# A change to a kernel

A Trainium2 kernel in raw Bass. Each change is traced through the code before it is run; then its result is given, and at the end why.

## The inputs

From the reference program:

~~~python
D_MODEL = 1024
BATCH = 1
SEQ = 512
DEPTH = 2
N_EVEN = (DEPTH + 1) // 2
N_ODD = DEPTH // 2
A_HEADS = 8
A_HEAD_DIM = 64
IDX_HEADS = 4
IDX_DIM = 64
TOPK_MAX = 256
Q_BLOCK = 128
B_HEADS = 4
B_DK = 64
B_DV = 128
GLA_RANK = 16
GLA_TAU = 16.0
GLA_CHUNK = 64
C_WIDTH = D_MODEL
CONV_WIDTH = 31
REL_BUCKETS = 32
REL_MAX_EXACT = 16
REL_MAX_DIST = 128
EPS = 1e-6
A_W = A_HEADS * A_HEAD_DIM
B_KW = B_HEADS * B_DK
B_VW = B_HEADS * B_DV
EVEN_SPLIT = [A_W, A_W, A_W, A_W,
              IDX_HEADS * IDX_DIM, IDX_DIM, IDX_HEADS,
              B_KW, B_KW, B_VW, B_VW, GLA_RANK]
EVEN_COLS = int(sum(EVEN_SPLIT))
ODD_SPLIT = [C_WIDTH, C_WIDTH, C_WIDTH]
ODD_COLS = int(sum(ODD_SPLIT))
MIX_W = A_W + B_VW
kernel_name = "hybrid_dsa_gla_conformer_block"
_drawn_inputs = setup_inputs
def setup_inputs(seed: int = 0) -> dict:
    key = jax.random.key(seed)
    ks = jax.random.split(key, 20)
    f32 = jnp.float32
    nrm = lambda k, shape, s: jax.random.normal(k, shape, f32) * s
    return {
        "x": nrm(ks[0], (BATCH, SEQ, D_MODEL), 1.0),
        "rel_bias": nrm(ks[1], (REL_BUCKETS, A_HEADS), 0.5),
        "norm_even": 1.0 + nrm(ks[2], (N_EVEN, D_MODEL), 0.02),
        "w_in_even": nrm(ks[3], (N_EVEN, D_MODEL, EVEN_COLS), D_MODEL ** -0.5),
        "w_gla_lr": nrm(ks[4], (N_EVEN, GLA_RANK, B_KW), GLA_RANK ** -0.5),
        "b_gla_lr": nrm(ks[5], (N_EVEN, B_KW), 0.1),
        "gla_norm": 1.0 + nrm(ks[6], (N_EVEN, B_DV), 0.02),
        "w_out_even": nrm(ks[7], (N_EVEN, MIX_W, D_MODEL), MIX_W ** -0.5),
        "norm_odd": 1.0 + nrm(ks[8], (N_ODD, D_MODEL), 0.02),
        "w_in_odd": nrm(ks[9], (N_ODD, D_MODEL, ODD_COLS), D_MODEL ** -0.5),
        "conv_w": nrm(ks[10], (N_ODD, CONV_WIDTH, C_WIDTH), CONV_WIDTH ** -0.5),
        "conv_b": nrm(ks[11], (N_ODD, C_WIDTH), 0.02),
        "conv_ln_g": 1.0 + nrm(ks[12], (N_ODD, C_WIDTH), 0.02),
        "conv_ln_b": nrm(ks[13], (N_ODD, C_WIDTH), 0.02),
        "w_out_odd": nrm(ks[14], (N_ODD, C_WIDTH, D_MODEL), C_WIDTH ** -0.5),
        "norm_f": 1.0 + nrm(ks[15], (D_MODEL,), 0.02),
    }
def setup_inputs(seed=0):
    import zlib
    import numpy as np
    out = dict(_drawn_inputs(seed))
    spreads = {}
    factors = {'norm_even': 2.949,
     'b_gla_lr': 2.97,
     'gla_norm': 6.568,
     'norm_odd': 6.336,
     'conv_b': 4.409,
     'conv_ln_g': 7.643,
     'conv_ln_b': 8.0,
     'norm_f': 2.864}
    for name, (base, spread) in spreads.items():
        noise = np.random.default_rng([zlib.crc32(name.encode()), seed]).standard_normal(out[name].shape)
        drawn = base * np.exp(spread * noise) if base else spread * noise
        out[name] = __import__('jax').numpy.asarray(drawn.astype(out[name].dtype))
    for name, factor in factors.items():
        out[name] = (out[name] * factor).astype(out[name].dtype)
    return out
~~~

## The kernel

This version passes the check below. Parts that the changes do not touch are left out, as marked.

~~~python
from contextlib import ExitStack
import concourse.bass as bass
from concourse import mybir
F32 = mybir.dt.float32
F32R = mybir.dt.float32r
BF16 = mybir.dt.bfloat16
I32 = mybir.dt.int32
U8 = mybir.dt.uint8
ALU = mybir.AluOpType
ACT = mybir.ActivationFunctionType
AX = mybir.AxisListType
P = 128
D = 1024
S = 512
KC = D // P
TB = S // P
HALF = S // 2
EPS = 1e-6
AH, AD = 8, 64
IH, ID = 4, 64
BH, DK, DV = 4, 64, 128
CH, NCHUNK = 64, 8
# ... lines 23 to 73 left out
def hybrid_trunk(nc, x, rel_bias, norm_even, w_in_even, w_gla_lr, b_gla_lr, gla_norm, w_out_even,
# ... lines 75 to 78 left out
    S_VB, S_QA, S_KA, S_VA, S_GB, S_GA, S_OE, S_ODD, S_OO = 4, 6, 8, 10, 12, 14, 16, 23, 35
    FIRST, evac_by = {}, []
    CHUNK, GATE = {}, {}
    BEGINS = [j for j, slot in enumerate(SLOTS) if slot[0] == "b" and (j < S_OE) == (j % 2 == 0)]
    for j, (kind, ks, pieces) in enumerate(SLOTS):
        if kind == "a":
            FIRST[j] = len(evac_by)
            if S_ODD <= j < S_OO:
                c0 = pieces[0][2]
                if c0 < D:
                    CHUNK[j] = c0 // P
                    evac_by += ["val", "act"]
                else:
                    GATE[j] = (c0 - 2 * D) // P
# ... lines 93 to 95 left out
        elif j in BEGINS:
            FIRST[j] = FIRST[j + 1] = len(evac_by)
            evac_by += ["residual" if j >= S_OE else "act"] * TB
    def evacs_through(g, who):
        return sum(1 for e in evac_by[:g + 1] if e == who)
# ... lines 101 to 106 left out
    with ctx:
# ... lines 108 to 126 left out
        r_vb = sb("r_vb", [P, 2048])
# ... lines 128 to 131 left out
        ident = sb("ident", [P, P])
# ... lines 133 to 167 left out
        va = r_va[:].rearrange("p (t d) -> p t d", t=TB)
        vb = r_vb[:].rearrange("p (t d) -> p t d", t=TB)
# ... lines 170 to 172 left out
        gate_a = r_qkb[:].rearrange("p (t d) -> p t d", t=TB)
        gate_b = vb
# ... lines 175 to 187 left out
        iota_i = r_vb[:, 0:128].bitcast(I32)
        iota_p = r_vb[:, 128:256].bitcast(I32)
        ixor = r_vb[:, 256:384].bitcast(I32)
        ixor_up = r_vb[:, 384:512].bitcast(I32)
        ishift = r_vb[:, 512:576].bitcast(I32)
        ixor_chunk = r_vb[:, 576:640].bitcast(I32)
        bias_by_dist = r_vb[0:AH, 1024:1664]
# ... lines 195 to 197 left out
        prob = [r_g[:, 1024 + 512 * i:1536 + 512 * i] for i in (0, 1)]
        probT = [r_g[:, 2048 + 512 * i:2560 + 512 * i] for i in (0, 1)]
# ... lines 200 to 205 left out
        sgl = [r_vb[:, 512 * i:512 * i + 512] for i in (0, 1)]
# ... lines 207 to 212 left out
        quad_diag = [[r_vb[:, 1024 + P * (2 * i + a):1024 + P * (2 * i + a + 1)] for a in range(2)] for i in range(2)]
# ... lines 214 to 218 left out
        late_b = r_vb[:, 0:1024]
# ... lines 220 to 231 left out
        def cols_k(t, c0, c1):
            return t[:].rearrange("p (k n) -> p k n", k=KC)[:, :, c0:c1]
# ... lines 234 to 239 left out
        bank = [ctx.enter_context(nc.psum_tensor(f"bank{i}", [P, 512], F32)) for i in range(8)]
# ... lines 241 to 288 left out
        group_done = sem("group_done")
        act_emptied = sem("act_emptied")
# ... lines 291 to 323 left out
        logit_ready = sem("logit_ready")
# ... lines 325 to 328 left out
        probT_ready = sem("probT_ready")
        pv_done = sem("pv_done")
        oa_emptied = sem("oa_emptied")
        gates_silu = sem("gates_silu")
# ... lines 333 to 339 left out
        lnsq_last = sem("lnsq_last")
        lnsq_four = sem("lnsq_four")
        lnvar_done = sem("lnvar_done")
        lnvar_ready = sem("lnvar_ready")
        lnrstd_ready = sem("lnrstd_ready")
        lnrstd_wide = sem("lnrstd_wide")
        topk_step = sem("topk_step")
        diag_ready = sem("diag_ready")
        quad_rows_ready = sem("quad_rows_ready")
        quad_w_in = sem("quad_w_in")
        u_stored = sem("u_stored")
        u_spread = [sem(f"u_spread{i}") for i in range(2)]
        taps_done = sem("taps_done")
        prod_ready = sem("prod_ready")
        pool_added = sem("pool_added")
        tap_step = sem("tap_step")
        mixed_b = sem("mixed_b")
        mixed_a = sem("mixed_a")
        scaled = sem("scaled")
        ln_silu = sem("ln_silu")
        m_ready = sem("m_ready")
        chunks_used = sem("chunks_used")
        weighted = sem("weighted")
        y_left = sem("y_left")
        y_right = sem("y_right")
        LEVELS = [32, 16, 8, 4, 2, 1]
        ITEMS = ["k"] + LEVELS
        ITEM_STEP = {6: ["k"], 7: [32], 8: [16, 8], 9: [4, 2], 10: [1]}
        ITEM_NO = {it: n for n, it in enumerate(ITEMS)}
        OB_FILLS = [f"ob{t}{par}" for t in range(TB) for par in range(2)]
        level = lambda lv: [(lv, r) for r in range(2)]
        KV_FILLS = [f"kv{c}" for c in range(NCHUNK - 1)]
        FILLS = ["k0", "k1"] + KV_FILLS + sum((level(lv) for lv in [0] + LEVELS), []) + OB_FILLS
        FILL_NO = {f: n for n, f in enumerate(FILLS)}
        LEVELS_IN = {(7, 1): (18, (0, 32)), (9, 0): (4, (16, 8))}
        LEVELS_AFTER = {(10, 1): (4, 2), (10, 5): (1,)}
# ... lines 376 to 381 stand in the diff
            elif S_OE <= j < S_ODD:
                eng.wait_ge(mix_unit, 2 * (j - S_OE) + 2)
            elif j in BEGINS:
                eng.wait_ge(half_used, BEGINS.index(j) + 1)
            else:
                eng.wait_ge(group_done, FIRST[j] + TB)
        def raw(j):
            if S_OE + 4 <= j < S_ODD:
                return (r_att, r_qa, r_ka)[j - S_OE - 4][:, 0:2048]
            return w_raw[j % 2][:]
        def proj_bank(g):
            return bank[g % 4 + (4 if g >= FIRST[S_ODD] else 0)]
        def odd_bank(half, c):
            b = (4 + (FIRST[S_ODD] + c // 2) % 4) if half == 0 else c // 2
            return bank[b][:, HALF * (c % 2):HALF * (c % 2) + HALF]
        def even_bank(half, c):
            b = (4, 5, 6, 7)[c // 2] if half == 0 else (2, 3, 4, 5)[c // 2]
            return bank[b][:, HALF * (c % 2):HALF * (c % 2) + HALF]
        m_bank = lambda c: bank[(2, 3, 0)[c % 3]]
        JOB = {S_ODD + 1 + c: c for c in range(KC)}
        def quad_no(c):
            return QUAD_CHUNKS.index(c) + 1
        block = ctx.enter_context(nc.Block())
        @block.sync
        def _(sp):
            x_rows = x[0].rearrange("(t p) d -> t p d", p=P)
            for t in (0, 1):
                sp.dma_start(x_t[:, t, :], x_rows[t]).then_inc(x_in[t], 16)
            sp.dma_start(even_rows[:], norm_even.rearrange("a (c p) -> (a c) p", p=P)).then_inc(even_in, 16)
            raw_0 = w_raw[0][:].rearrange("p (k n) -> p k n", k=KC)
            src_0 = WSRC["e"].rearrange("(k p) n -> p k n", p=P)[:, :, C_QI:C_QI + 2 * P]
            sp.dma_start(raw_0[:, 0:4, :], src_0[:, 0:4, :]).then_inc(first_raw, 16)
            sp.dma_start(raw_0[:, 4:KC, :], src_0[:, 4:KC, :]).then_inc(raw_in[0], 16)
            for t in (2, 3):
                sp.dma_start(x_t[:, t, :], x_rows[t]).then_inc(x_in[t], 16)
# ... lines 417 to 419 left out
            def load(j):
# ... lines 421 to 429 left out
                elif j >= 2:
                    sp.wait_ge(lo_ready, j - 1)
                for at, m, c0, n in pieces:
                    if kind == "a":
                        dst = w_raw[j % 2][:].rearrange("p (k n) -> p k n", k=KC)[:, :, at:at + n]
                        src = WSRC[m].rearrange("(k p) n -> p k n", p=P)[:, :, c0:c0 + n]
                    else:
                        dst = w_raw[j % 2][:].rearrange("p (k n) -> p k n", k=4)
                        src = WSRC[m].rearrange("(k p) n -> p k n", p=P)[:, ks[0]:ks[0] + 4, c0:c0 + n]
# ... lines 439 to 457 left out
            for j in range(3, NS):
                if j == 4:
                    sp.wait_ge(ki_ready, 1)
                    sp.dma_start(kiT[ID:2 * ID, :], kiT[0:ID, :]).then_inc(ki_twice, 16)
                    sp.wait_ge(act_emptied, 3)
# ... lines 463 to 470 left out
                if j == 9:
                    sp.wait_ge(act_emptied, evacs_through(FIRST[S_VB] + TB - 1, "act"))
# ... lines 473 to 516 left out
                if j == S_OE + 3:
                    sp.wait_ge(logit_ready, NSTEP)
                    sp.dma_start(x_t, x[0].rearrange("(t p) d -> p t d", p=P)).then_inc(x_again, 16)
                    sp.wait_ge(qk_done, NSTEP)
# ... lines 521 to 539 left out
        def _(pool):
# ... lines 541 to 548 left out
            link(nc.gpsimd.memset(ident[:], 0.0))
            link(affine(ident[:], ident[:], ALU.not_equal, 1.0, -1, 1))
# ... lines 551 to 588 left out
            def masked_bias(n):
# ... lines 590 to 596 left out
                if n >= 2:
                    pool.wait_ge(logit_ready, n - 1)
# ... lines 599 to 620 left out
            def part_lo(c0, c1):
                return nc.gpsimd.tensor_tensor(w_lo[0][:, c0:c1], w_raw[0][:, c0:c1], w_hi[0][:, c0:c1].bitcast(F32),
# ... lines 623 to 675 left out
            for s_ in range(NS):
# ... lines 677 to 702 left out
                elif s_ + 2 == S_ODD:
                    quarter_lo(S_ODD, 0)
                    quarter_lo(S_ODD, 1)
                elif s_ + 2 < NS and s_ != 2:
# ... lines 707 to 730 left out
        def _(act):
# ... lines 732 to 753 left out
            def empty(g, dst, rows=P, scale=1.0, func=ACT.Copy):
                act.wait_ge(group_done, g + 1)
                nc.scalar.activation(dst, proj_bank(g)[0:rows, :], func, scale=scale).then_inc(act_emptied, 1)
# ... lines 757 to 781 left out
            def soft(n):
                act.wait_ge(max_ready, n + 1)
                if n >= 2:
                    act.wait_ge(probT_done, n - 1)
                w = P * (n // AH + 1)
                nc.scalar.activation(prob[n % 2][:, 0:w], logit[n % 2][:, 0:w], ACT.Exp, bias=neg_max[:, n:n + 1],
                                     accum_out=row_sum[:, n:n + 1]).then_inc(prob_ready, 1)
            for s_ in range(S_OE):
                if s_ != 2:
                    split_hi(s_ + 2)
                g = FIRST[s_]
                if s_ == 0:
                    empty(g, qiT[:, 0, :])
                    empty(g + 1, qiT[:, 1, :])
                elif s_ == 1:
                    act.wait_ge(group_done, g + 1)
                    nc.scalar.activation(kiT[0:ID, :], proj_bank(g)[0:ID, :], ACT.Copy).then_inc(ki_ready, 1)
                    nc.scalar.activation(lwT[ID:M_KI, :], proj_bank(g)[ID:M_KI, :], ACT.Copy).then_inc(act_emptied, 1)
                elif s_ == 2:
                    empty(g, qbT[:, 0:S], scale=DK ** -0.5)
# ... lines 802 to 816 left out
                    empty(g + 1, qbT[:, S:], scale=DK ** -0.5)
# ... lines 818 to 821 left out
                elif s_ == 3:
                    empty(g, kbT[:, 0:S])
                    empty(g + 1, kbT[:, S:])
# ... lines 825 to 828 left out
                                         ACT.Copy).then_inc(decay_ready, 1)
                elif s_ == S_VB + 1:
                    act.wait_ge(bias_stored, 16)
                    act.wait_ge(masks_ready, 1)
                    for t in range(TB):
                        empty(g + t, vb[:, t, :])
                    exps("k")
                elif S_QA <= s_ < S_VA:
                    its = ITEM_STEP.get(s_ + 1, [])
                    c = 2 * (s_ - S_QA) if s_ < S_KA else 2 * (s_ - S_KA)
                    if s_ == S_QA:
                        act.wait_ge(pvec_ready, 3)
                        nc.scalar.activation(quad_rows[:], pvec[:, :, 0:8].rearrange("p c (a q) -> p q a c", q=4),
                                             ACT.Copy).then_inc(quad_rows_ready, 1)
                        for q in range(4):
                            rows = slice(32 * q, 32 * q + 32)
                            link(nc.scalar.activation(ident_4[rows, :], ident[rows, rows], ACT.Copy))
                    if s_ == S_KA:
                        act.wait_ge(score_step, 3 * IH)
                    dst = qaT if s_ < S_KA else kaT
                    sc = AD ** -0.5 if s_ < S_KA else 1.0
                    empty(g, dst[:, c, :], scale=sc)
                    if its:
                        exps(its[0])
                    empty(g + 1, dst[:, c + 1, :], scale=sc)
                    for it in its[1:]:
                        exps(it)
                elif s_ == S_VA + 1:
                    act.wait_ge(mask_ready, 3)
                    for t in range(TB):
                        empty(g + t, va[:, t, :])
                    act.wait_ge(fill_emptied, len(FILLS))
                    soft(0)
                    soft(1)
                    for t in range(TB):
                        nc.scalar.activation(sq_b[t], ob[:, t, :], ACT.Square).then_inc(ob_squared, 1)
# ... lines 865 to 882 stand in the diff
            b_norm = pb3[:, 2:3]
            def two_chunks(b):
                return bank[b][:].rearrange("p (c t) -> p c t", c=2)
            wait_slot_used(act, S_OE - 1)
            for n in range(2):
                act.wait_ge(mixed_T, n + 1)
                nc.scalar.activation(hT_hi[:, 4 + 2 * n:6 + 2 * n, HALF:S], two_chunks(n), ACT.Copy,
                                     scale=b_norm).then_inc(mix_hi, 1)
                nc.scalar.activation(late_b[:, 512 * n:512 * n + 512], bank[n][:], ACT.Copy,
                                     scale=b_norm).then_inc(late_kept, 1)
            for n in range(2):
                act.wait_ge(mixed_T, 5 + n)
                nc.scalar.activation(hT_hi[:, 2 * n:2 * n + 2, 0:HALF], two_chunks(4 + n), ACT.Copy).then_inc(mix_hi, 1)
            split_hi(S_OE + 2)
            for n in range(2):
                act.wait_ge(mixed_T, 7 + n)
                nc.scalar.activation(hT_hi[:, 2 * n:2 * n + 2, HALF:S], two_chunks(n), ACT.Copy).then_inc(mix_hi, 1)
            act.wait_ge(s3_ready, 2)
            nc.scalar.activation(s3_hi, s3, ACT.Copy).then_inc(mix_hi, 1)
            split_hi(S_OE + 3)
            act.wait_ge(s1_ready, 2)
            nc.scalar.activation(hT_hi[:, 4:KC, 0:HALF], s1.rearrange("p (c t) -> p c t", c=4), ACT.Copy).then_inc(mix_hi, 1)
            for n in range(2):
                cols = slice(512 * n, 512 * n + 512)
                nc.scalar.activation(s2_hi[:, cols], bank[4 + n][:], ACT.Copy).then_inc(mix_hi, 1)
            split_hi(S_OE + 4)
            act.wait_ge(s4_ready, 4)
            for n in range(2):
                cols = slice(512 * n, 512 * n + 512)
                nc.scalar.activation(s4_hi[:, cols], bank[n][:], ACT.Copy).then_inc(mix_hi, 1)
            split_hi(S_OE + 5)
            def mix_square(t, half, n, added):
                act.wait_ge(mix_added, added)
                if n:
                    act.wait_ge(half_squares, n)
                nc.scalar.activation(mix_junk, x_t[:, t, 512 * half:512 * half + 512], ACT.Square, scale=D ** -0.5,
                                     accum_out=half_sq[:, TB * half + t:TB * half + t + 1]).then_inc(half_squares, 1)
            odd_row = lambda c: pvec[:, c, ROW_NO:ROW_NO + 1]
            mix_square(2, 0, 0, 3)
# ... lines 922 to 934 left out
            def row_squares(base, n0, half, squared=lambda t: None, rows=range(TB)):
                for t in rows:
                    act.wait_ge(dve_emptied, base + TB * half + t + 1)
                    n = TB * half + t
                    if n0 + n:
                        act.wait_ge(half_squares, n0 + n)
# ... lines 941 to 943 left out
            def products(c, first=0, last=POOL_TAPS):
# ... lines 945 to 947 left out
                for k in range(first, last):
# ... lines 949 to 953 left out
                    elif k == 1:
# ... lines 955 to 968 left out
            for s_ in range(S_ODD, S_OO):
                split_hi(s_ + 2)
                g = FIRST[s_]
                if s_ in CHUNK:
# ... lines 973 to 986 left out
                    nc.scalar.activation(sgl[c % 2], proj_bank(g + 1)[:], ACT.Sigmoid).then_inc(act_emptied, 1)
                    if s_ in JOB:
                        products(JOB[s_], first=5 if c == 1 else 0)
                else:
# ... lines 991 to 995 left out
                    empty(g, gate_s(c), func=ACT.Silu)
                    if s_ == S_OO - 2:
                        centre_squares()
                    if s_ < S_OO - 1:
                        empty(g + 1, gate_s(c + 1), func=ACT.Silu)
            def norm_silu(c):
# ... lines 1002 to 1004 left out
                nc.scalar.activation(m_bank(c)[:], conv_y(c), ACT.Silu, scale=pvec[:, c, ROW_LG:ROW_LG + 1],
# ... lines 1006 to 1011 left out
            for c in range(KC):
                if c == 1:
                    empty(FIRST[S_OO - 1] + 1, gate_s(KC - 1), func=ACT.Silu)
# ... lines 1015 to 1032 left out
        def _(dve):
# ... lines 1034 to 1044 left out
            def row_variance(t, n0, half):
                dve.wait_ge(half_squares, n0 + TB * half + t + 1)
# ... lines 1047 to 1082 left out
            for half in range(2):
                part, cols = slice(CH * half, CH * half + CH), slice(CH * half, CH * half + CH)
                nc.vector.tensor_copy(level_mask[part, 6, :], ident[part, cols])
# ... lines 1086 to 1228 left out
            late_topk(1, 4)
            empty_levels(16, 8)
            late_topk(4, 5)
            operand(4)
            operand(2)
            late_topk(5, 10)
            empty_levels(4, 2)
            late_topk(10, 11)
            operand(1)
            late_topk(11, 13)
            empty_levels(1)
            late_topk(13, 16)
            topk_masks()
            for f in OB_FILLS:
                empty_fill(f)
            def logits(n):
                tb, h = divmod(n, AH)
                w = P * (tb + 1)
                dve.wait_ge(qk_done, n + 1)
                if n >= 2:
                    dve.wait_ge(prob_ready, n - 1)
                dve.wait_ge(masked_ready, n + 1)
                nc.vector.tensor_tensor_reduce(out=logit[n % 2][:, 0:w], in0=bank[4 + n % 2][:, 0:w],
                                               in1=masked[n % 2][:, 0:w], scale=1.0, scalar=-3.0e38, op0=ALU.add,
                                               op1=ALU.max, accum_out=row_max[:, n:n + 1]).then_inc(logit_ready, 1)
                dve.wait_ge(logit_ready, n + 1)
                nc.vector.tensor_scalar(neg_max[:, n:n + 1], row_max[:, n:n + 1], -1.0, None,
                                        ALU.mult).then_inc(max_ready, 1)
            def empty_oa(tb):
                dve.wait_ge(pv_done, AH * (tb + 1))
                link(nc.vector.reciprocal(row_inv[:, AH * tb:AH * tb + AH], row_sum[:, AH * tb:AH * tb + AH]))
                inv = row_inv[:, AH * tb:AH * tb + AH].unsqueeze(2).to_broadcast([P, AH, AD])
                nc.vector.tensor_tensor(oa[:, tb, :].rearrange("p (h d) -> p h d", h=AH),
                                        bank[7][:].rearrange("p (h d) -> p h d", h=AH), inv,
                                        ALU.mult).then_inc(oa_emptied, 1)
# ... lines 1264 to 1276 stand in the diff
                    dve.wait_ge(ob_squared, n + 1)
                    nc.vector.tensor_reduce(stat[:, 4 * n:4 * n + 4], sq_b[n].rearrange("p (h e) -> p h e", h=BH),
                                            AX.X, ALU.add).then_inc(ob_summed, 1)
                if n == TB:
                    dve.wait_ge(ob_summed, TB)
# ... lines 1282 to 1288 stand in the diff
                    dve.wait_ge(ob_rstd, 1)
# ... lines 1290 to 1296 stand in the diff
            empty_oa(TB - 1)
            dve.wait_ge(oa_emptied, TB)
            dve.wait_ge(act_emptied, evacs_through(FIRST[S_GA] + TB - 1, "act"))
            nc.vector.tensor_tensor(oa[:, TB - 1, :], oa[:, TB - 1, :], gate_a[:, TB - 1, :],
                                    ALU.mult).then_inc(mixed_a, 1)
            b_norm = pb3[:, 2:3]
            EARLY, LATE = slice(0, HALF), slice(HALF, S)
            def two_chunks(b):
                return bank[b][:].rearrange("p (c t) -> p c t", c=2)
            def low_of_bank(b, dst, hi, count):
                dve.wait_ge(mix_hi, count)
                nc.vector.tensor_tensor(dst, bank[b][:], hi.bitcast(F32), ALU.subtract).then_inc(mix_low, 1)
            def low_of_chunks(b, cs, cols, count):
                dve.wait_ge(mix_hi, count)
                nc.vector.tensor_tensor(hT_lo[:, cs, cols], two_chunks(b), hT_hi[:, cs, cols].bitcast(F32),
                                        ALU.subtract).then_inc(mix_low, 1)
            def mix_add(b, t, half, unit):
                dve.wait_ge(mix_unit, unit)
                xs = x_t[:, t, 512 * half:512 * half + 512]
                nc.vector.tensor_tensor(xs, bank[b][:], xs, ALU.add).then_inc(mix_added, 1)
            for n in range(2):
                cs = slice(4 + 2 * n, 6 + 2 * n)
                dve.wait_ge(late_kept, n + 1)
                dve.wait_ge(mix_hi, n + 1)
                nc.vector.tensor_tensor(hT_lo[:, cs, LATE], late_b.rearrange("p (c t) -> p c t", c=4)[:, 2 * n:2 * n + 2, :],
                                        hT_hi[:, cs, LATE].bitcast(F32), ALU.subtract).then_inc(mix_low, 1)
            for n in range(2):
                cols = slice(512 * n, 512 * n + 512)
                dve.wait_ge(mixed_T, 3 + n)
                nc.vector.scalar_tensor_tensor(out=s3[:, cols], in0=bank[2 + n][:], scalar=b_norm, in1=late_b[:, cols],
                                               op0=ALU.mult, op1=ALU.subtract).then_inc(s3_ready, 1)
            for n in range(2):
                low_of_chunks(4 + n, slice(2 * n, 2 * n + 2), EARLY, 3 + n)
            for n in range(2):
                cols = slice(512 * n, 512 * n + 512)
                dve.wait_ge(s3_ready, n + 1)
# ... lines 1333 to 1368 left out
            def residual(s0, variance, scaled_rows, added=lambda t, half: None):
                for half in range(2):
                    for t in range(TB):
                        g = FIRST[s0 + 2 * half] + t
# ... lines 1373 to 1422 left out
            def glu(c):
                g = FIRST[chunk_slots[c]]
                dve.wait_ge(act_emptied, evacs_through(g + 1, "act"))
# ... lines 1426 to 1516 left out
            def gated(c):
                dve.wait_ge(ln_silu, c + 1)
                dve.wait_ge(act_emptied, evacs_through(FIRST[S_OO] - (1 if c == KC - 1 else 2), "act"))
# ... lines 1520 to 1549 left out
        def _(pe):
# ... lines 1551 to 1554 left out
            def even_rows_in(t):
# ... lines 1556 to 1559 left out
                for c in range(KC):
                    pe.wait_ge(normed, 2 * t + (1 if c < 4 else 2))
                    ins = nc.tensor.transpose(even_bank(half, c)[:, P * (t % 2):P * (t % 2) + P], hx(t, c), ident[:])
                    if t % 2:
                        ins.then_inc(hT_in_bank, 1)
            def params_transposed():
                pe.wait_ge(params_in, 16 * 10)
                for c in range(KC):
                    nc.tensor.transpose(bank[7][:, NROW * c:NROW * c + NROW], param_rows[0:NROW, P * c:P * c + P],
                                        ident[0:NROW, 0:NROW])
                nc.tensor.transpose(bank[7][:, KC * NROW:KC * NROW + 3], small_rows[:], ident[0:3, 0:3])
                nc.tensor.transpose(bank[7][0:AH, AT_REL:AT_REL + NB], rel_in_rows[:],
                                    ident[0:NB, 0:NB]).then_inc(params_T, 1)
# ... lines 1573 to 1575 left out
            nc.tensor.transpose(bank[2][:, 0:KC], even_rows[:], ident[0:KC, 0:KC]).then_inc(even_T, 1)
# ... lines 1577 to 1579 left out
            def bank_free(g):
# ... lines 1581 to 1587 left out
                if FIRST[S_ODD] <= g < FIRST[S_ODD] + 4:
                    pe.wait_ge(hT_ready, R_ODD + 2 * (g - FIRST[S_ODD]) + 2)
                    return
                if evac_by[g - 4] == "act":
                    pe.wait_ge(act_emptied, evacs_through(g - 4, "act"))
                elif evac_by[g - 4] == "val":
                    pe.wait_ge(u_ready, evacs_through(g - 4, "val"))
                else:
                    pe.wait_ge(dve_emptied, evacs_through(g - 4, "residual"))
            def slot_ready(j):
                pe.wait_ge(lo_ready, j + 1)
            def group_a(j, i, between={}, signal={}):
                g = FIRST[j] + i
# ... lines 1601 to 1615 left out
            def unit_b(j, t, part=(0, 4), hT_base=None):
                g = FIRST[j] + t
# ... lines 1618 to 1630 left out
                if part[1] == 4:
                    if final:
                        ins.then_inc(group_done, 1)
                    elif t == TB - 1:
# ... lines 1635 to 1667 left out
            pe.wait_ge(act_emptied, 3)
            pe.wait_ge(hT_ready, 2 * KC)
            for t in range(TB):
                ins = nc.tensor.transpose(bank[6][:, (RANK + IH) * t:(RANK + IH) * (t + 1)],
                                          lwT[ID:M_KI, P * t:P * t + P], ident[ID:M_KI, ID:M_KI])
# ... lines 1673 to 1681 left out
            def index_pair(n):
# ... lines 1683 to 1690 left out
                for c0, c1 in ((0, w // 2), (w // 2, w)):
                    for i in range(2):
                        ins = nc.tensor.matmul(bank[IDX_BANK[(n + i) % 4]][:, c0:c1], qiT[64 * i:64 * i + 64, h // 2, P * tb:P * tb + P],
                                               kiT[64 * i:64 * i + 64, c0:c1], start=True, stop=True)
                        if c1 == w:
# ... lines 1696 to 1700 left out
            def fill(f):
# ... lines 1702 to 1705 left out
                if f in ("k0", "k1"):
# ... lines 1707 to 1711 left out
                    for a, t in enumerate((0, 1) if f == "k0" else (2, 3)):
                        for i in range(2):
                            ins = nc.tensor.transpose(b[:, 256 * a + P * i:256 * a + P * i + P],
                                                      lin[0][:, S * i + P * t:S * i + P * t + P], ident[:])
# ... lines 1716 to 1720 left out
            def chunk_products(fs):
                n, c = FILL_NO[fs[0]], int(fs[0][2])
                pe.wait_ge(fill_emptied, FILL_NO["k1"] + 1)
                pe.wait_ge(act_emptied, evacs_through(FIRST[S_VB] + TB - 1, "act"))
# ... lines 1725 to 1755 left out
            def outputs_b(t, inside):
# ... lines 1757 to 1759 left out
                def add_to(h, c, weights, values, start=False, stop=False):
                    q0 = CH * (c % 2)
                    return nc.tensor.matmul(bank[4 + (n + h % 2) % 4][q0:q0 + CH, DV * (h // 2):DV * (h // 2) + DV],
                                            weights, values, start=start, stop=stop, skip_group_check=True)
                if inside:
                    pe.wait_ge(vb_turned_in, 16 * 4)
                    for two in range(2):
                        for c in (2 * t, 2 * t + 1):
                            for i in range(2):
                                h, k0 = 2 * two + i, CH * ((c + i) % 2)
                                v = vb_turned[k0:k0 + CH, t, two, :] if i else vb[k0:k0 + CH, t, DV * h:DV * h + DV]
                                ins = add_to(h, c, attn[k0:k0 + CH, TB * (2 * i + two) + t, :], v,
                                             start=two == 0, stop=c == 0)
                    ins.then_inc(inside_done, 1)
                    return
                pe.wait_ge(inside_done, t + 1)
                pe.wait_ge(q_decayed, 1)
                for h in range(BH):
                    p0 = 64 * (h % 2)
                    for c in (2 * t, 2 * t + 1):
                        if c:
                            at = S * (h // 2) + CH * c
                            ins = add_to(h, c, q_dec[p0:p0 + 64, at:at + CH],
                                         chunk_state(c)[p0:p0 + 64, DV * (h // 2):DV * (h // 2) + DV], stop=True)
                    if h >= 2:
                        ins.then_inc(fill_done, 1)
            def levels(lvs):
                for lv in lvs:
                    whole_level(lv)
            def among(s_, half):
                if (s_, half) == (7, 0):
                    return {6: lambda: key_rows(("k0", "k1")), 16: lambda: chunk_products(KV_FILLS)}
                if (s_, half) in LEVELS_IN:
                    n, lvs = LEVELS_IN[s_, half]
                    return {n: lambda: levels(lvs)}
                return {}
            def qk_pair(n):
                tb, h = divmod(n, AH)
                w = P * (tb + 1)
                if n == 0:
                    pe.wait_ge(fill_emptied, len(FILLS))
# ... lines 1801 to 1807 stand in the diff
                                               kaT[64 * i:64 * i + 64, h // 2, c0:c1], start=True, stop=True)
                        if c1 == w:
                            ins.then_inc(qk_done, 1)
# ... lines 1811 to 1820 stand in the diff
                pe.wait_ge(probT_ready, n + 1)
                if n == 0:
# ... lines 1823 to 1835 stand in the diff
                if SLOTS[s_][0] == "a":
                    for half in range(2):
                        group_a(s_, half, between=among(s_, half))
                elif s_ < ATT_S0:
                    for i in range(2 * TB):
                        unit_b(s_, i // 2, part=(2 * (i % 2), 2 * (i % 2) + 2))
                        levels(LEVELS_AFTER.get((s_, i), ()))
                    if s_ == ATT_S0 - 1:
                        for first in (0, 2):
                            for inside in (True, False):
                                outputs_b(first, inside)
                                outputs_b(first + 1, inside)
                else:
# ... lines 1849 to 1862 stand in the diff
                    for c in range(2):
                        for t in range(2):
                            at = HALF * c + P * t
                            ins = nc.tensor.transpose(bank[first_bank + n][:, at:at + P],
                                                      hx(first_t + t, first_chunk + 2 * n + c), ident[:])
                    ins.then_inc(mixed_T, 1)
            def mix_operand(n, i, t):
                cols, early, late = slice(HALF * i + P * t, HALF * i + P * t + P), slice(P * t, P * t + P), \
                    slice(HALF + P * t, HALF + P * t + P)
                if MIX[n] in ("late a", "late b"):
                    c = i + (4 if MIX[n] == "late b" else 0)
                    return hT_hi[:, c, late], hT_lo[:, c, late]
                if MIX[n] in ("early a", "s1"):
                    c = i + (4 if MIX[n] == "s1" else 0)
                    return hT_hi[:, c, early], hT_lo[:, c, early]
                hi, lo = {"s2": (s2_hi, s2_lo), "s3": (s3_hi, s3_lo), "s4": (s4_hi, s4_lo)}[MIX[n]]
                return hi[:, cols], lo[:, cols]
            MIX_BANK = {"late b": 6, "late a": 2, "s1": 2, "s2": 6, "s3": 6, "early a": 6, "s4": 2}
            HIGH = {"late b": 2, "late a": 6, "s1": 8, "s2": 10, "s3": 7, "early a": 4, "s4": 12}
            LOW = {"late b": 2, "late a": 6, "early a": 4, "s2": 8, "s4": 10}
            LOW_S = {"s3": 1, "s1": 2}
            FREED = {"s2": 1, "s1": 3, "s3": 7, "early a": 9, "s4": 5}
            def mixed_unit(n, t):
                name = MIX[n]
                j = S_OE + n
                if name == "late a":
                    pe.wait_ge(s3_ready, 2)
                elif name in FREED:
                    pe.wait_ge(mix_added, FREED[name] + t)
                b = bank[MIX_BANK[name] + t]
                wh = w_hi[j % 3][:].rearrange("p (k n) -> p k n", k=4)
                wl = w_lo[j % 3][:].rearrange("p (k n) -> p k n", k=4)
                if t == 0:
                    pe.wait_ge(mix_hi, HIGH[name])
                for q in range(3):
                    if q == 1 and t == 0:
                        slot_ready(j)
                    if q == 2 and t == 0:
                        if name in LOW:
                            pe.wait_ge(mix_low, LOW[name])
                        else:
                            pe.wait_ge(s_low, LOW_S[name])
                    for i in range(4):
                        hi, lo = mix_operand(n, i, t)
                        ins = nc.tensor.matmul(b[:], lo if q == 2 else hi, (wl if q == 1 else wh)[:, i, :],
# ... lines 1908 to 1916 stand in the diff
            def odd_rows(half):
                if half:
                    pe.wait_ge(mix_added, 14)
                for t in (2 * half, 2 * half + 1):
                    for c in range(KC):
                        pe.wait_ge(normed, 2 * (TB + t) + (1 if c < 4 else 2))
                        ins = nc.tensor.transpose(odd_bank(half, c)[:, P * (t % 2):P * (t % 2) + P], hx(t, c), ident[:])
                        if t % 2:
                            ins.then_inc(hT_in_bank, 1)
            for n in range(len(MIX)):
                pe.wait_ge(hi_ready, S_OE + n)
                for t in range(2):
                    if n == 0 and t == 1:
                        pe.wait_ge(mix_low, 2)
                        pe.wait_ge(late_kept, 2)
                        pe.wait_ge(mixed_a, 2)
                        quad_transposes(0, 2, 0)
                        pe.wait_ge(oa_emptied, TB)
                    if n == len(MIX) - 1 and t == 1:
                        odd_rows(0)
                    mixed_unit(n, t)
            def group_half(i, half, between={}):
                g = FIRST[S_ODD] + i
                if half == 0:
                    bank_free(g)
                cols = slice(HALF * half, HALF * half + HALF)
                wh = w_hi[S_ODD % 3][:].rearrange("p (k n) -> p k n", k=KC)
                wl = w_lo[S_ODD % 3][:].rearrange("p (k n) -> p k n", k=KC)
                for k in range(KC):
                    if k in between:
                        between[k]()
                    if i == 0:
                        pe.wait_ge(hT_ready, R_ODD + KC * half + k + 1)
                    for q, (w, h) in enumerate(((wh, hT_hi), (wh, hT_lo), (wl, hT_hi))):
                        ins = nc.tensor.matmul(proj_bank(g)[:, cols], w[:, k, P * i:P * i + P], h[:, k, cols],
# ... lines 1952 to 1978 left out
            def square_sum(half):
                pe.wait_ge(lnsq_four, half + 1)
                for t in range(TB):
                    for q0 in (0, 64):
                        ins = nc.tensor.matmul(bank[0][q0:q0 + 64, t:t + 1], ln_sq[4 * half][:, P * t + q0:P * t + q0 + 64],
# ... lines 1984 to 1987 left out
            def spread_rstd():
                pe.wait_ge(lnrstd_ready, 1)
                for t in range(TB):
                    ins = nc.tensor.matmul(bank[1][:, P * t:P * t + P], rstd[:, t:t + 1].to_broadcast([P, P]), ident[:],
# ... lines 1992 to 1994 left out
            for s_ in range(S_ODD, S_OO):
# ... lines 1996 to 2001 left out
                elif s_ < S_OO - 1:
# ... lines 2003 to 2008 left out
            def first_chunk_out():
# ... lines 2010 to 2012 left out
                for t in range(TB):
                    bank_free(FIRST[S_OO] + t)
                    for n, w in enumerate((wh, wl)):
                        nc.tensor.matmul(proj_bank(FIRST[S_OO] + t)[:], hT_hi[:, 0, P * t:P * t + P], w[:, 0, :],
                                         start=(n == 0), stop=False)
                pe.wait_ge(hT_ready, R_OUT + 1)
                for t in range(TB):
                    nc.tensor.matmul(proj_bank(FIRST[S_OO] + t)[:], hT_lo[:, 0, P * t:P * t + P], wh[:, 0, :],
                                     start=False, stop=False)
            bank_free(FIRST[S_OO])
            keep_clock(WARM_LN, proj_bank(FIRST[S_OO]))
# ... lines 2024 to 2053 left out
~~~

## The check

Each version is built for the chip and then run in the instruction-level simulator with its race detector on. The run must end, and the outputs must be finite and agree with the reference within bounds. A version can fail by a data race, a semaphore race, a deadlock, NaN or inf, wrong values, a read of memory that it has not written, or a refusal by the build. The simulator fills memory that was never written with NaN and refuses most reads of bytes that still belong to an earlier tile.

## Change 1, to the kernel above

~~~diff
--- before.py
+++ after.py
@@ -376,6 +376,7 @@
         LAST_FILL = {"k": FILL_NO["k1"], **{lv: FILL_NO[(lv, 1)] for lv in LEVELS}}
         NSTEP = TB * AH
         ATT_S0 = S_GB
+        PT_BANK = lambda n: 4 if n == NSTEP - 1 else 6
         def wait_slot_used(eng, j):
             if SLOTS[j][0] == "a":
                 eng.wait_ge(group_done, FIRST[j] + (1 if j == 1 else 2))
@@ -865,18 +866,20 @@
                 elif s_ >= ATT_S0:
                     for u in range(TB):
                         n0 = AH * (s_ - ATT_S0) + 2 * u
-                        for n in (n0 + 2, n0 + 3):
-                            if n < NSTEP:
-                                soft(n)
+                        if n0 + 2 < NSTEP:
+                            soft(n0 + 2)
+                        if s_ == S_GA and u < 2:
+                            act.wait_ge(act_emptied, evacs_through(FIRST[S_GB] + 2 * u + 1, "act"))
+                            half = gate_b[:, 2 * u:2 * u + 2, :]
+                            nc.scalar.activation(half, half, ACT.Silu).then_inc(gates_silu, 1)
+                        if n0 + 3 < NSTEP:
+                            soft(n0 + 3)
                         if s_ == S_GB + 1:
                             if u == 0:
                                 act.wait_ge(fill_done, len(FILLS))
                             empty(g + u, gate_b[:, u, :])
                         if s_ == S_GA + 1 and u < TB - 1:
                             empty(g + u, gate_a[:, u, :])
-                    if s_ == S_GB + 1:
-                        act.wait_ge(act_emptied, evacs_through(FIRST[S_GB] + 3, "act"))
-                        nc.scalar.activation(r_vb[:], r_vb[:], ACT.Silu).then_inc(gates_silu, 1)
             act.wait_ge(act_emptied, evacs_through(FIRST[S_GA] + 2, "act"))
             nc.scalar.activation(gate_a[:, 0:TB - 1, :], gate_a[:, 0:TB - 1, :], ACT.Silu).then_inc(gates_silu, 1)
             empty(FIRST[S_GA] + TB - 1, gate_a[:, TB - 1, :], func=ACT.Silu)
@@ -1264,13 +1267,13 @@
             logits(0)
             logits(1)
             for n in range(NSTEP):
-                if n + 2 < NSTEP:
-                    logits(n + 2)
                 w = P * (n // AH + 1)
                 dve.wait_ge(probT_done, n + 1)
                 if n >= 2:
                     dve.wait_ge(pv_done, n - 1)
-                nc.vector.tensor_copy(probT[n % 2][:, 0:w], bank[6][:, 0:w]).then_inc(probT_ready, 1)
+                nc.vector.tensor_copy(probT[n % 2][:, 0:w], bank[PT_BANK(n)][:, 0:w]).then_inc(probT_ready, 1)
+                if n + 2 < NSTEP:
+                    logits(n + 2)
                 if n % AH == 0 and n:
                     empty_oa(n // AH - 1)
                 if n < TB:
@@ -1282,7 +1285,7 @@
                     nc.vector.tensor_scalar(stat[:], stat[:], 1.0 / DV, EPS, ALU.mult, ALU.add).then_inc(ob_var, 1)
                 if n in range(20, 20 + TB):
                     t = n - 20
-                    dve.wait_ge(gates_silu, 1)
+                    dve.wait_ge(gates_silu, t // 2 + 1)
                     nc.vector.tensor_tensor(ob[:, t, :], ob[:, t, :], gate_b[:, t, :], ALU.mult).then_inc(mixed_b, 1)
                 if n in range(10, 10 + TB):
                     t = n - 10
@@ -1290,7 +1293,7 @@
                     heads = ob[:, t, :].rearrange("p (h e) -> p h e", h=BH)
                     link(nc.vector.tensor_tensor(heads, heads, rstd[:, BH * t:BH * t + BH].unsqueeze(2).to_broadcast(
                         [P, BH, DV]), ALU.mult))
-            dve.wait_ge(gates_silu, 2)
+            dve.wait_ge(gates_silu, 3)
             dve.wait_ge(oa_emptied, TB - 1)
             nc.vector.tensor_tensor(oa[:, 0:TB - 1, :], oa[:, 0:TB - 1, :], gate_a[:, 0:TB - 1, :],
                                     ALU.mult).then_inc(mixed_a, 1)
@@ -1801,7 +1804,7 @@
                     pe.wait_ge(act_emptied, evacs_through(FIRST[S_VA] - 1, "act"))
                 else:
                     pe.wait_ge(logit_ready, n)
-                for c0, c1 in ((0, w // 2), (w // 2, w)):
+                for c0, c1 in ((0, w // 2), (w // 2, w)) if tb else ((0, w),):
                     for i in range(2):
                         ins = nc.tensor.matmul(bank[4 + i][:, c0:c1],
                                                qaT[64 * i:64 * i + 64, h // 2, P * tb:P * tb + P],
@@ -1811,10 +1814,12 @@
             def prob_transpose(n):
                 tb = n // AH
                 pe.wait_ge(prob_ready, n + 1)
-                if n >= 1:
+                if n == NSTEP - 1:
+                    pe.wait_ge(logit_ready, n)
+                elif n >= 1:
                     pe.wait_ge(probT_ready, n)
                 for i in range(tb + 1):
-                    ins = nc.tensor.transpose(bank[6][:, P * i:P * i + P], prob[n % 2][:, P * i:P * i + P], ident[:])
+                    ins = nc.tensor.transpose(bank[PT_BANK(n)][:, P * i:P * i + P], prob[n % 2][:, P * i:P * i + P], ident[:])
                 ins.then_inc(probT_done, 1)
             def pv(n):
                 tb, h = divmod(n, AH)
@@ -1823,13 +1828,17 @@
                     pe.wait_ge(act_emptied, evacs_through(FIRST[S_VA] + 3, "act"))
                 if h == 0 and tb:
                     pe.wait_ge(oa_emptied, tb)
+                m = P if tb == 0 else P // 2
                 for i in range(tb + 1):
-                    ins = nc.tensor.matmul(bank[7][:, AD * h:AD * h + AD], probT[n % 2][:, P * i:P * i + P],
-                                           va[:, i, AD * h:AD * h + AD], start=(i == 0), stop=(i == tb))
+                    for q0 in range(0, P, m):
+                        ins = nc.tensor.matmul(bank[7][q0:q0 + m, AD * h:AD * h + AD],
+                                               probT[n % 2][:, P * i + q0:P * i + q0 + m],
+                                               va[:, i, AD * h:AD * h + AD], start=(i == 0), stop=(i == tb))
                 ins.then_inc(pv_done, 1)
             def attend(n):
                 prob_transpose(n)
-                if n:
+                if n and n % 2 == 0:
+                    pv(n - 2)
                     pv(n - 1)
             for s_ in range(3, S_OE):
                 slot_ready(s_)
@@ -1849,14 +1858,15 @@
                     for t in range(TB):
                         for half in range(2):
                             n = AH * (s_ - ATT_S0) + 2 * t + half - 1
-                            if half and 0 < n < NSTEP - 2:
-                                qk_pair(n + 2)
                             unit_b(s_, t, part=(2 * half, 2 * half + 2))
-                            if n <= 0:
-                                qk_pair(2 * n + 2)
                             if n >= 0:
                                 attend(n)
+                            if n < 0:
+                                qk_pair(0)
+                            elif n % 2 == 0 and n + 2 < NSTEP:
+                                qk_pair(n + 2)
             attend(NSTEP - 1)
+            pv(NSTEP - 2)
             pv(NSTEP - 1)
             def quad_transposes(first_chunk, first_t, first_bank):
                 for n in range(2):
@@ -1908,9 +1918,10 @@
                                                start=(n < 3 and q == 0 and i == 0), stop=(q == 2 and i == 3),
                                                skip_group_check=True)
                 ins.then_inc(mix_unit, 1)
-            pe.wait_ge(act_emptied, evacs_through(FIRST[S_GA] + TB - 1, "act"))
+            pe.wait_ge(act_emptied, evacs_through(FIRST[S_GA] + 2, "act"))
             pe.wait_ge(mixed_b, TB)
             quad_transposes(4, 2, 0)
+            pe.wait_ge(act_emptied, evacs_through(FIRST[S_GA] + TB - 1, "act"))
             quad_transposes(4, 0, 2)
             pe.wait_ge(mixed_a, 1)
             quad_transposes(0, 0, 4)
~~~

### Trace

**1. Inventory, in diff order.**
- `PT_BANK(n)`: bank 6, but bank 4 for n = 31.
- ACT loop: the `r_vb` Silu becomes two halves of `gate_b` in step S_GA, placed between two `soft` calls; `gates_silu` gains one increment.
- DVE loop: `logits(n + 2)` moves behind the probT copy, which reads `PT_BANK(n)`.
- DVE waits on `gates_silu`: `t // 2 + 1`, and 3.
- `qk_pair`: one column range when tb = 0.
- `prob_transpose`: n = 31 waits `logit_ready` 31 and writes bank 4.
- `pv`: outputs split into 64-partition halves when tb > 0.
- `attend`: two `pv` calls on even n.
- PE loop: `qk_pair` moves behind `attend`; `pv(30)` joins the tail.
- Tail: `act_emptied` is waited for in two stages around `quad_transposes(4, 2, 0)`.

**2. PE order.** n = AH*(s_-12)+2t+half-1 runs from -1 to 30.
- n=-1: unit, qk_pair(0).
- n=0: unit, pt(0), qk_pair(2).
- n=1: unit, pt(1).
- n=2: unit, pt(2), pv(0), pv(1), qk_pair(4).
- n=28: pt(28), pv(26), pv(27), qk_pair(30).
- n=30: pt(30), pv(28), pv(29).
- Tail: pt(31), pv(30), pv(31).

Each qk pair 0..30 and each pv 0..31 occurs once.

**3. Can DVE and PE block each other?** DVE starts with logits(0) and logits(1), fed by qk_pair(0). At n=0 copy(0) needs pt(0), which needs soft(0). Then logits(2) needs `qk_done` 3, and qk_pair(2) waits only for `logit_ready` 2. At n=2 the copy needs `pv_done` 1; pv(0) stands after pt(2) and needs only copy(0). At n=3, pt(3) needs copy(2), and copy(3) needs `pv_done` 2, from pv(1) in attend(2). In general pt(n) needs copy(n-1), which needs pv(n-3). For even n, pv(n-3) is issued in attend(n-2); for odd n, in attend(n-1). At the end copy(31) needs `pv_done` 30, that is pv(29), issued before pt(31). No cycle here.

**4. Tile-row change.** At DVE n=8: copy(8), logits(10), then `empty_oa(0)` waits `pv_done` 8. pv(7) is in attend(8) and qk_pair(10) follows it, waiting `logit_ready` 10, which is logits(9) at DVE n=7. pv(8) waits `oa_emptied` 1, but it is not issued until attend(10). pt(9) comes before that and needs only copy(8). The order resolves.

**5. ACT against PE.** In step 12 the last soft is soft(9), needing logits(9) behind copy(7), hence pt(7) in PE slot 12 at t=3, half=1 (n=6) or slot 13's first unit (n=7). It is the latter. That unit needs hi and lo of slot 13, and `split_hi(s_ + 2)` made hi one step earlier. In step 13 soft(17) needs pt(15), behind the first unit of slot 14, whose bank was freed by `empty(g + 0, ...)` after soft(11). soft(31) needs pt(29) in slot 15. Nothing closes into a ring. Pool's exact order of masks and low parts is left out; the visible wait `logit_ready, n - 1` and the two-slot lead of `s_ + 2` leave room.

**6. Buffer reuse.** probT[n%2] is overwritten after `pv_done` n-1, meaning pv(n-2) finished. `prob[n%2]` is rewritten after `probT_done` n-1, meaning pt(n-2) finished. Banks 4 and 5 are rewritten by qk_pair(n) after `logit_ready` n, so logits(n-2) and logits(n-1) have both read. `logit[n%2]` still waits `prob_ready` n-1. All protected.

**7. Is bank 4 free for pt(31)?** Its last content is qk(30), read by logits(30), and `pe.wait_ge(logit_ready, n)` with n=31 covers that read. logits(31) uses bank 5 and copy(30) uses bank 6. Copy(31) waits `probT_done` 32 and reads bank 4. The next write, `quad_transposes(0, 0, 4)`, follows pv(31), which waited `probT_ready` 32. Bank 6 is next written by "late b", after pv(30) waited `probT_ready` 31.

**8. Split pv.** Do two open groups in bank 7 erase each other? The Trainium skill's PSUM page puts a `first_mm` clear at bank × written 32-partition quadrants. With m=64, q0=0 touches quadrants 0 and 1, q0=64 quadrants 2 and 3. Thus i=0 starts each half and i=1..tb adds within it. Earlier heads lose only bits, not data, and are complete. Stationary `[128, 64]` gives 64 output partitions at start 0 or 64, a legal column tile; `square_sum` already has such outputs. `pv_done` sits on the last matmul, and matmuls complete in program order per the skill's TensorE page. How the check treats the two interleaved groups is not stated; they occupy disjoint partitions.

**9. qk with one range.** For tb=0, w=128: two matmuls, each with c1 == w, so `qk_done` rises by two as before. Row tiles 0 and 64 go to banks 4 and 5 separately.

**10. Gates.** `gate_b` is `r_vb` as [128, 4, 512]; it is filled at step 13 and silued at step 14 with waits through FIRST[S_GB]+1 and +3. Increment 1 covers t=0,1 and DVE n=20,21 wait 1; increment 2 covers t=2,3 and n=22,23 wait 2. The second half follows soft(20), which needs logits(20) at DVE n=18, ahead of the wait. The third increment is `gate_a`'s, matched by the wait for 3. One engine increments, in FIFO order. Any unseen waiter on `gates_silu` cannot be judged.

**11. Tail banks.** Visible evacuations: slot 0 two groups, slot 1 one, slots 2 and 3 two each, so FIRST[S_VB]=7, then 11, 15, 19, 23, and FIRST[S_GA]=27. Groups 27..30 lie in banks 3, 0, 1, 2. The first wait covers 27..29, so banks 0 and 1 are free for `quad_transposes(4, 2, 0)`. Group 30 in bank 2 is covered by the second wait before banks 2 and 3 are written. `mixed_b` TB still guards the `ob` source. Bank 7 is guarded by `oa_emptied, TB`.

**12. Weighing.** No fault is reached. The riskiest new access is the early write of banks 0 and 1; group 29 maps to bank 1 and the wait through FIRST[S_GA]+2 closes it. Residual doubts are the check's view of the split groups and Pool's unseen order. The forecast is a pass.

Verdict before the run: it passes the check (chance of passing: 84 in 100).

### Result

The version passed the check.

## Why change 1 passed

A near version failed with a data race:

~~~text
PsumBankConflict: PSUM bank conflict (core 0): PE WRITE(bank1) and the earlier Activation READ(bank1) both use PSUM bank 1, partitions 0-31, and nothing orders them: the earlier instruction is Activation instruction #142 and engine PE is only synchronized with Activation instructions through #140.
Prior Instruction I-1074 : ACT Activation wait:S[group_done]>=30 out=[dt.float32@r_qkb_set+1024:[[2048, 128], [1, 512]]] in=[dt.float32@bank1_set:[[512, 128], [1, 512]], 0, 1, 0] func=ActivationFunctionType.Silu  update:S[act_emptied]++1
[cut]
~~~

From that version to this one:

~~~diff
--- before.py
+++ after.py
@@ -879,10 +879,9 @@
                                 act.wait_ge(fill_done, len(FILLS))
                             empty(g + u, gate_b[:, u, :])
-                        if s_ == S_GA + 1 and u < 2:
+                        if s_ == S_GA + 1 and u < TB - 1:
                             empty(g + u, gate_a[:, u, :])
-            act.wait_ge(act_emptied, evacs_through(FIRST[S_GA] + 1, "act"))
-            nc.scalar.activation(gate_a[:, 0:2, :], gate_a[:, 0:2, :], ACT.Silu).then_inc(gates_silu, 1)
-            for t in (2, 3):
-                empty(FIRST[S_GA] + t, gate_a[:, t, :], func=ACT.Silu)
+            act.wait_ge(act_emptied, evacs_through(FIRST[S_GA] + 2, "act"))
+            nc.scalar.activation(gate_a[:, 0:TB - 1, :], gate_a[:, 0:TB - 1, :], ACT.Silu).then_inc(gates_silu, 1)
+            empty(FIRST[S_GA] + TB - 1, gate_a[:, TB - 1, :], func=ACT.Silu)
             b_norm = pb3[:, 2:3]
             def two_chunks(b):
@@ -1296,5 +1295,4 @@
                         [P, BH, DV]), ALU.mult))
             dve.wait_ge(gates_silu, 3)
-            dve.wait_ge(act_emptied, evacs_through(FIRST[S_GA] + 2, "act"))
             dve.wait_ge(oa_emptied, TB - 1)
             nc.vector.tensor_tensor(oa[:, 0:TB - 1, :], oa[:, 0:TB - 1, :], gate_a[:, 0:TB - 1, :],
@@ -1921,5 +1919,5 @@
                                                skip_group_check=True)
                 ins.then_inc(mix_unit, 1)
-            pe.wait_ge(act_emptied, evacs_through(FIRST[S_GA] + 1, "act"))
+            pe.wait_ge(act_emptied, evacs_through(FIRST[S_GA] + 2, "act"))
             pe.wait_ge(mixed_b, TB)
             quad_transposes(4, 2, 0)
~~~

The easiest place to break is the tail, where the change lets `quad_transposes(4, 2, 0)` write banks 0 and 1 before the last gate group is evacuated. With `bank[g % 4 ...]` and `FIRST[S_GA]` = 27, groups 28 and 29 sit in banks 0 and 1, and group 30 in bank 2. `pe.wait_ge(act_emptied, evacs_through(FIRST[S_GA] + 2, "act"))` covers group 29. The fuller wait, through `TB - 1`, still precedes `quad_transposes(4, 0, 2)`, which writes banks 2 and 3.

The near version waited only through `FIRST[S_GA] + 1`, group 28, while Activation emptied t = 2 and 3 after the loop with `func=ACT.Silu`. Its message names that read: `wait:S[group_done]>=30` is g = 29, the input is bank1, and PE is synchronized only through #140 while the read is #142. The writer is likely the second bank of `quad_transposes(4, 2, 0)`.

The message's rule, which the PSUM page shares, is that two engines on one bank and quadrant must be ordered. Here the later threshold orders them, and group 29 is now emptied inside the loop. Before the change, PE waited through `TB - 1` ahead of both transposes.

The trace in hindsight. The forecast was right. Step 11 decided it: group 29 in bank 1, covered by the wait through `FIRST[S_GA] + 2`; the message's `group_done>=30` on bank1 confirms that mapping. Step 3 is false in "needs only copy(0)": the printed `pv` code also waits on `act_emptied` through `FIRST[S_VA] + 3`. Step 4 is false in "needs only copy(8)": pt(9) also waits `prob_ready` 10. Neither wait closes a cycle. Step 5 left Pool's masks and low parts unseen, step 8 the check's view of the split groups, and step 10 any unseen waiter on `gates_silu`. Step 7 placed "late b" as the next writer of bank 6, though the order in `MIX` is not printed. The pass settles these doubts for the build and simulator only; the chip was not run.

To carry over. When a wait before PSUM reuse is lowered to an earlier evacuation, map each group number to its bank and check that the new threshold covers the last reader of every bank written before the next wait.
